# A change to a kernel

A Trainium2 kernel in Tile for eight cores. Each change is traced through the code before it is run; then its result is given, and at the end why.

## The inputs

From the reference program:

~~~python
D_MODEL = 1024
BATCH = 1
SEQ = 512
DEPTH = 1
GRID_W = 64
CTX_LEN = 256
D_CONV = 1024
CONV_WIDTH = 31
N_HEADS = 8
QK_NOPE = 128
QK_ROPE = 64
V_DIM = 128
Q_LORA = 384
KV_LORA = 256
ROPE_THETA = 10000.0
Q_BLOCK = 128
ATTN_SCALE = (QK_NOPE + QK_ROPE) ** -0.5
D_FF = ((8 * D_MODEL // 3 + 255) // 256) * 256
EPS = 1e-6
_OFF_Q = 2 * D_CONV
_OFF_KV = _OFF_Q + Q_LORA
_OFF_KR = _OFF_KV + KV_LORA
_OFF_GATE = _OFF_KR + QK_ROPE
D_IN = _OFF_GATE + 2 * D_MODEL
kernel_name = "hybrid_conformer_mla_dit_block"
_first_inputs = setup_float32
_narrow_inputs = setup_float32
~~~

The reference program's inputs, by name, type and shape, before any split over the cores:

~~~text
x: bfloat16 [1, 512, 1024]
c: bfloat16 [1, 1024]
ctx: bfloat16 [1, 256, 1024]
c_ctx: bfloat16 [1024]
w_mod: bfloat16 [1, 1024, 6144]
b_mod: bfloat16 [1, 6144]
g_mix: bfloat16 [1, 1024]
g_ffn: bfloat16 [1, 1024]
w_in: bfloat16 [1, 1024, 4800]
g_q: bfloat16 [1, 384]
g_kv: bfloat16 [1, 256]
w_uq: bfloat16 [1, 384, 1536]
w_ukv: bfloat16 [1, 256, 2048]
w_o_mla: bfloat16 [1, 1024, 1024]
w_dw: bfloat16 [1, 31, 1024]
b_dw: bfloat16 [1, 1024]
ln_g: bfloat16 [1, 1024]
ln_b: bfloat16 [1, 1024]
w_pw: bfloat16 [1, 1024, 1024]
w_out: bfloat16 [1, 1024, 1024]
w_13: bfloat16 [1, 1024, 5632]
w_2: bfloat16 [1, 2816, 1024]
g_final: bfloat16 [1024]
~~~

## The kernel

This version passes the check below.

~~~python
import numpy as np
import concourse.bass as bass
import concourse.tile as tile
from concourse import mybir
BF = mybir.dt.bfloat16
H = mybir.dt.float16
F32 = mybir.dt.float32
AF = mybir.ActivationFunctionType
OP = mybir.AluOpType
AX = mybir.AxisListType
G = [list(range(8))]
P = 128
EPS = 1e-6
SCALE = 192.0 ** -0.5
ALL = ("core_a", "core_b", "hbm")
def input_shard_spec():
    return {
        "x": (None, ("core_a", "core_b"), None), "ctx": (None, ("core_a", "core_b"), None),
        "b_dw": (None, ALL),
        "w_dw": (None, None, ALL), "w_uq": (None, None, ALL), "w_ukv": (None, None, ALL),
    }
def _tables():
    tok = np.arange(512)
    inv = 10000.0 ** (-np.arange(0, 32, 2, dtype=np.float64) / 32.0)
    ang = np.zeros((64, 512))
    sgn = np.zeros((64, 1))
    for i in range(64):
        pos = tok // 64 if i < 32 else tok % 64
        ang[i] = pos * inv[i % 16]
        sgn[i] = -1.0 if (i % 32) < 16 else 1.0
    cs = np.concatenate([np.cos(ang), np.sin(ang) * sgn], axis=0)
    perm = np.zeros((128, 128))
    for i in range(64):
        perm[i, i] = 1.0
        perm[i ^ 16, 64 + i] = 1.0
    dup = np.zeros((128, 128))
    for i in range(64):
        for a in (0, 64):
            for b in (0, 64):
                dup[a + i, b + i] = 1.0
    big = np.concatenate([np.eye(128), perm, dup, cs], axis=1).astype(np.float16)
    flags = np.zeros((8, 128, 4), np.float32)
    for r in range(8):
        m = 1.0 - r % 2
        flags[r, :, 0] = m
        flags[r, :, 1] = 1.0 - m
        flags[r, :, 2] = 1.0 / 384 if r % 2 == 0 else 1.0 / 256
    return big, flags.reshape(1024, 4)
def kernel(tc: tile.TileContext, ins: dict, outs: list) -> None:
    nc = tc.nc
    v, act, pe, gp, sp = nc.vector, nc.scalar, nc.tensor, nc.gpsimd, nc.sync
    from contextlib import ExitStack
    es = ExitStack()
    es.enter_context(nc.allow_non_contiguous_dma("strided weight slices"))
    es.enter_context(nc.allow_low_precision("16-bit activations"))
    big_np, flag_np = _tables()
    cdram = nc.inline_tensor(big_np, name="ctab")
    fdram = nc.inline_tensor(flag_np, name="ftab")
    pool = es.enter_context(tc.sbuf_pool(name="sb", bufs=1))
    share = {"wm01": "B", "h2E0": "B", "wag": "C", "h2E2": "C", "hxE": "A", "yE": "A",
             "wl": "E", "x1E": "E", "yn": "f0", "x2": "f0", "ye": "f1", "h2": "f1",
             "latEx": "L", "wm24": "L", "w2": "w2", "hE0": "kp", "hE1": "krr", "hE2": "kn", "hh0": "vv", "hh1": "xn", "hh2": "cn", "m1": "sg",
             "ot": "w_out", "accP": "m2", "accPb": "uc2", "tmp0": "f0", "tmp1": "f1", "tmp2": "xn", "tmp3": "cn", "riE": "ct", "h2E1": "xt", "h2s": "w_o_mla", "yE": "w_pw", "x1b": "diag"}
    def T(shape, dt, name):
        return pool.tile(shape, dt, name=name, tag=share.get(name, name))
    def xchg(dst, src, stream, pat="R p f -> S p R f", a2a=False):
        with tc.collective(replica_groups=G, shared_outs=[dst], sems=1, stream=stream) as cc:
            (recv,) = cc.sems
            kw = {"rearrange" if a2a else "repeat": pat}
            inc = cc.remote_dma_broadcast_einops(dst, src, remote_sem=recv, **kw)
            cc.wait_inc(recv, inc, acquire=[dst])
    class Group:
        def __init__(self, outs, stream):
            self.cm = tc.collective(replica_groups=G, shared_outs=outs, sems=len(outs), stream=stream)
            self.cc = self.cm.__enter__()
            self.sems = list(self.cc.sems)
        def send(self, dst, src, pat="R p f -> S p R f", a2a=False):
            kw = {"rearrange" if a2a else "repeat": pat}
            sem = self.sems.pop(0)
            inc = self.cc.remote_dma_broadcast_einops(dst, src, remote_sem=sem, **kw)
            self.cc.wait_inc(sem, inc, acquire=[dst])
        def close(self):
            self.cm.__exit__(None, None, None)
    A2A = "R p S f -> S p R f"
    row = lambda ap: ap.flatten().rearrange("(a b) -> a b", b=P)
    ms = tc.manual_schedule(engines={mybir.EngineType.PE, mybir.EngineType.Activation, mybir.EngineType.DVE, mybir.EngineType.SP, mybir.EngineType.Pool})
    es.enter_context(ms)
    I32 = mybir.dt.int32
    epst = T([P, 1], F32, "epst")
    c2 = T([P, 2, 8], BF, "c2")
    xt = T([P, 1024], BF, "xt")
    ct = T([64, 1024], BF, "ct")
    ctab = T([P, 896], H, "ctab")
    vecA = T([61, P], BF, "vecA")
    vecC = T([64, P], BF, "vecC")
    fl = T([P, 4], F32, "fl")
    ident, perm, dup, csq = ctab[:, 0:P], ctab[0:64, P:2 * P], ctab[:, 2 * P:3 * P], ctab[:, 384:896]
    sp.dma_start(out=xt[:], in_=ins["x"][0])
    act.dma_start(out=c2[:, 0, :], in_=ins["c"][0].rearrange("(p k) -> p k", p=P))
    act.dma_start(out=c2[:, 1, :], in_=ins["c_ctx"][:].rearrange("(p k) -> p k", p=P))
    act.dma_start(out=ct[:], in_=ins["ctx"][0])
    act.preload_act_table_set("natural_log_exp_and_others")
    pid = sp.partition_id()
    c_id = pid % 2
    wmv = ins["w_mod"][0].rearrange("(p k) c -> p k c", p=P)
    winv = ins["w_in"][0].rearrange("(k p) c -> p k c", p=P)
    wm01 = T([P, 8, 256], BF, "wm01")
    sp.dma_start(out=wm01[:], in_=wmv[:, :, bass.ds(pid * 256, 256)])
    sp.dma_start(out=vecA[0:48, :], in_=row(ins["b_mod"][:, :]))
    sp.dma_start(out=vecA[48:56, :], in_=row(ins["g_mix"][:, :]))
    sp.dma_start(out=vecA[56:59, :], in_=row(ins["g_q"][:, :]))
    sp.dma_start(out=vecA[59:61, :], in_=row(ins["g_kv"][:, :]))
    sp.dma_start(out=fl[:], in_=fdram[bass.ds(pid * P, P), :])
    wl = T([P, 8, 384], BF, "wl")
    for k in (0, 2):
        sp.dma_start(out=wl[:, k:k + 2], in_=winv[:, k:k + 2, bass.ds(2048 + c_id * 384, 384)])
    v.memset(epst[:], EPS)
    ones = T([P, P], BF, "ones")
    v.memset(ones[:], 1.0)
    ss = T([P, 2], F32, "ss")
    rs = T([P, 2], F32, "rs")
    v.memset(ss[:], 1.0)
    gt = T([P, 3], F32, "gt")
    v.memset(gt[:], 1.0)
    up = T([P, 542], BF, "up")
    gp.memset(up[:], 0.0)
    kp = T([P, 768], H, "kp")
    gp.memset(kp[64:128, 512:768], 0.0)
    pidv = v.partition_id()
    tv = pidv // 2
    cv = pidv % 2
    def rsqrt(dst, src, scale):
        act.activation(dst, src, AF.Ln, scale=scale, bias=epst[:])
        act.activation(dst, dst, AF.Exp, scale=-0.5)
    wz = T([P, 512], BF, "wz")
    v.memset(wz[:], 0.0)
    def warm(n, tag):
        w = pp.tile([P, 512], F32, name="wrm", tag=tag, bufs=1)
        for _ in range(n):
            pe.matmul(w[:], wz[:, 0:P], wz[:], start=True, stop=True)
    psA = tc.psum_pool(name="psA", bufs=1)
    pp = psA.__enter__()
    small = lambda shape, dt, name: pp.tile(shape, dt, name=name, tag="small", bufs=1)
    xn = T([P, 1024], H, "xn")
    cn = T([64, 1024], H, "cn")
    ce = T([P, 16], F32, "ce")
    c2f = c2[:].rearrange("p j k -> p (j k)")
    v.tensor_scalar(ce[:], c2f, -80.0, None, OP.max)
    act.activation(ce[:], ce[:], AF.Exp, scale=-1.0)
    act.dma_start(out=ctab[:], in_=cdram[:, :])
    v.scalar_tensor_tensor(xn[:], xt[:], 1.0, xt[:], OP.mult, OP.mult, accum_out=ss[:, 0:1])
    act.activation(rs[:, 0:1], ss[:, 0:1], AF.Ln, scale=1.0 / 1024, bias=epst[:])
    act.activation(rs[:, 0:1], rs[:, 0:1], AF.Exp, scale=-0.5)
    v.tensor_scalar(ce[:], ce[:], 1.0, None, OP.add)
    v.reciprocal(ce[:], ce[:])
    sc = T([P, 8, 2], BF, "sc")
    v.tensor_tensor(sc[:].rearrange("p k j -> p j k"), ce[:].rearrange("p (j k) -> p j k", j=2), c2[:], OP.mult)
    act.activation(cn[:], ct[:], AF.Square, accum_out=ss[0:64, 1:2])
    act.activation(rs[:, 1:2], ss[:, 1:2], AF.Ln, scale=1.0 / 1024, bias=epst[:])
    act.activation(rs[:, 1:2], rs[:, 1:2], AF.Exp, scale=-0.5)
    v.tensor_scalar(xn[:], xt[:], rs[:, 0:1], None, OP.mult)
    v.tensor_copy(wl[0:1, 4, 0:1], xn[0:1, 0:1])
    sp.dma_start(out=wl[:, 4:8], in_=winv[:, 4:8, bass.ds(2048 + c_id * 384, 384)])
    wag = T([P, 2, 8, P], BF, "wag")
    for i in (1, 0):
        sp.dma_start(out=wag[:, i], in_=winv[:, :, bass.ds(i * 1024 + pid * P, P)])
    warm(4, "lp0")
    mp = small([P, 4], F32, "mp")
    for h in range(2):
        for k in range(8):
            pe.matmul(mp[:, 2 * h:2 * h + 2], wm01[:, k, h * P:(h + 1) * P], sc[:, k, :], start=(k == 0), stop=(k == 7))
    md = T([P, 4], F32, "md")
    v.tensor_copy(md[:], mp[:])
    mdE = T([P, 8, 4], F32, "mdE")
    xchg(mdE[:], md[:], "m")
    v.tensor_scalar(cn[:], ct[:], rs[0:64, 1:2], None, OP.mult)
    sp.dma_start(out=vecC[0:31, :], in_=ins["w_dw"][0])
    sp.dma_start(out=vecC[31:32, :], in_=ins["b_dw"][:, :])
    for i, n in enumerate(["g_ffn", "ln_g", "ln_b"]):
        act.dma_start(out=vecC[32 + 8 * i:40 + 8 * i, :], in_=row(ins[n][:, :]))
    act.dma_start(out=vecC[56:64, :], in_=row(ins["g_final"][:]))
    idb = T([P, P], BF, "idb")
    v.tensor_copy(idb[:], ident)
    xTp = [pp.tile([P, 4, P], H, name=f"xTp{i}") for i in range(2)]
    cTp = [pp.tile([P, 5 - 2 * i, 64], H, name=f"cTp{i}") for i in range(2)]
    for k in range(8):
        pe.transpose(xTp[k // 4][:, k % 4, :], xn[:, k * P:(k + 1) * P], ident)
    vpA = small([P, 61], BF, "vpA")
    pe.transpose(vpA[:], vecA[:], idb[0:61, 0:61])
    vA = T([P, 61], F32, "vA")
    v.tensor_copy(vA[:], vpA[:])
    warm(2, "lp1")
    for k in range(8):
        pe.transpose(cTp[k // 5][:, k % 5, :], cn[:, k * P:(k + 1) * P], ctab[0:64, 0:64])
    warm(2, "lp2")
    b1 = T([P, 8], F32, "b1")
    v.tensor_scalar(b1[:], vA[:, 8:16], 1.0, None, OP.add)
    mdv = mdE[:].rearrange("p r (h j) -> p (r h) j", h=2)
    bc2 = lambda ap: ap.unsqueeze(2).broadcast_to([P, 8, 2])
    tA = T([P, 8, 2], F32, "tA")
    tB = T([P, 8, 2], F32, "tB")
    v.tensor_tensor(tA[:], mdv[:, 8:16, :], bc2(b1[:]), OP.add)
    v.tensor_tensor(tB[:], mdv[:, 0:8, :], bc2(vA[:, 0:8]), OP.add)
    v.tensor_tensor(tA[:], tA[:], bc2(vA[:, 48:56]), OP.mult)
    wuq = T([P, 3, 192], BF, "wuq")
    wukv = T([P, 2, 256], BF, "wukv")
    hx = T([P, 8, 192], H, "hx")
    hxo = T([P, 512], H, "hxo")
    hxE = T([P, 8, 512], H, "hxE")
    wg = T([P, 8, 256], BF, "wg")
    mod_v = lambda out, src, k, j: v.tensor_scalar(out, src, tA[:, k, j:j + 1], tB[:, k, j:j + 1], OP.mult, OP.add)
    mod_a = lambda out, src, k, j: act.activation(out, src, AF.Identity, scale=tA[:, k, j:j + 1], bias=tB[:, k, j:j + 1])
    gr = Group([hxE[:, :, 0:256], hxE[:, :, 256:512]], "h")
    def own_half(i):
        v.tensor_copy(hxo[:, 256 * i:256 * i + 256].rearrange("p (k f) -> p k f", k=4), hx[:, 4 * i:4 * i + 4, bass.ds(cv * 64, 64)])
        gr.send(hxE[:, :, 256 * i:256 * i + 256], hxo[:, 256 * i:256 * i + 256])
    for k in range(4):
        mod_v(hx[:, k, 0:128], xTp[0][:, k, :], k, 0)
        mod_a(hx[:, 4 + k, 0:128], xTp[1][:, k, :], 4 + k, 0)
    own_half(0)
    for k in range(5):
        mod_v(hx[:, k, 128:192], cTp[0][:, k, :], k, 1)
        if k < 3:
            mod_a(hx[:, 5 + k, 128:192], cTp[1][:, k, :], 5 + k, 1)
        if k == 1:
            own_half(1)
    gr.close()
    for w in (wuq[0:1, 0, 0:1], wukv[0:1, 0, 0:1], wg[0:1, 0, 0:1]):
        v.tensor_copy(w, hxo[0:1, 511:512])
    sp.dma_start(out=wukv[:], in_=ins["w_ukv"][0].rearrange("(k p) c -> p k c", p=P))
    sp.dma_start(out=wuq[:], in_=ins["w_uq"][0].rearrange("(k p) c -> p k c", p=P))
    sp.dma_start(out=wg[:, 0:4], in_=winv[:, 0:4, bass.ds(2752 + pid * 256, 256)])
    gs = T([P, 3], F32, "gs")
    v.tensor_copy(gt[:, 0:2], vA[:, 59:61])
    v.tensor_scalar(gt[:], gt[:], fl[:, 1:2], None, OP.mult)
    v.scalar_tensor_tensor(gs[:], vA[:, 56:59], fl[:, 0:1], gt[:], OP.mult, OP.add)
    hxv = hxE[:].rearrange("p r (k f) -> p k r f", k=8)
    lps = [pp.tile([P, 192], F32, name=f"lp{j}", tag=f"lp{j}") for j in range(3)]
    for k in (0, 1, 5, 2, 6, 3, 4, 7):
        for j in range(3):
            pe.matmul(lps[j][:], wl[:, k, j * P:(j + 1) * P], hx[:, k, :], start=(k == 0), stop=(k == 7))
    xrp = pp.tile([P, 8, P], BF, name="xrp", tag="cTp1")
    for k in range(8):
        pe.transpose(xrp[:, k, :], xt[:, k * P:(k + 1) * P], idb[:])
    lsq = T([P, 3, 192], BF, "lsq")
    act.activation(lsq[:, 0, :], lps[0][:], AF.Square)
    act.activation(lsq[:, 1, :], lps[1][:], AF.Square)
    act.activation(lsq[:, 2, :], lps[2][:], AF.Square, scale=fl[:, 0:1])
    lsp = small([P, 192], F32, "lsp")
    for j in range(3):
        pe.matmul(lsp[:], ones[:], lsq[:, j, :], start=(j == 0), stop=(j == 2))
    lr = T([P, 192], F32, "lr")
    lrh = T([P, 192], H, "lrh")
    lr2 = T([P, 192], H, "lr2")
    act.activation(lr[:], lsp[:], AF.Ln, scale=fl[:, 2:3], bias=epst[:])
    act.activation(lrh[:], lr[:], AF.Exp, scale=-0.5)
    lg = T([P, 3, 192], H, "lg")
    for j in range(3):
        v.tensor_scalar(lg[:, j, :], lps[j][:], gs[:, j:j + 1], None, OP.mult)
    latx = T([P, 3, 128], H, "latx")
    latc = T([P, 3, 64], H, "latc")
    latEx = T([P, 8, 384], H, "latEx")
    latEc = T([P, 8, 192], H, "latEc")
    v.tensor_scalar(lr2[:], lrh[:], fl[:, 0:1], fl[:, 1:2], OP.mult, OP.add)
    gr = Group([latEx[:], latEc[:]], "l")
    for dst, e, c0, c1 in ((latx, latEx, 0, 128), (latc, latEc, 128, 192)):
        v.tensor_tensor(dst[:, 0:2, :], lg[:, 0:2, c0:c1], lrh[:, c0:c1].unsqueeze(1).broadcast_to([P, 2, c1 - c0]), OP.mult)
        v.tensor_tensor(dst[:, 2, :], lg[:, 2, c0:c1], lr2[:, c0:c1], OP.mult)
        gr.send(e[:], dst[:].rearrange("p j f -> p (j f)"))
    gr.close()
    us = T([P, 8, 128], BF, "us")
    attE = T([P, 8, 64], BF, "attE")
    gE = T([P, 8, 128], H, "gE")
    md2E = T([P, 32], F32, "md2E")
    gr = Group([us[:, :, 0:64], md2E[:].rearrange("p (r f) -> p r f", r=8), attE[:], gE[:]], "c")
    lvx = latEx[:].rearrange("p (t g) (j f) -> p g j t f", g=2, j=3)
    lvc = latEc[:].rearrange("p (t g) (j f) -> p g j t f", g=2, j=3)
    act.preload_act_table_set("exp_and_others")
    wsq = {n: T([P, 8, 1024], BF, n) for n in ("w_o_mla", "w_pw", "w_out")}
    wm24 = T([P, 8, 512], BF, "wm24")
    w13 = T([P, 8, 2, 384], BF, "w13")
    w2 = T([P, 22, 512], BF, "w2")
    f0 = nc.s_assert_within(pid * 384 - ((pid + 1) // 8) * 256, 0, 2432)
    pieces = {"wg": (wg[0:1, 4, 0:1], wg[:, 4:8], winv[:, 4:8, bass.ds(2752 + pid * 256, 256)]),
              "m24a": (wm24[0:1, 0, 0:1], wm24[:, 0:4], wmv[:, 0:4, bass.ds(2048 + pid * 512, 512)]),
              "m24b": (wm24[0:1, 4, 0:1], wm24[:, 4:8], wmv[:, 4:8, bass.ds(2048 + pid * 512, 512)])}
    for a_, n in (("o", "w_o_mla"), ("p", "w_pw"), ("t", "w_out")):
        wv = ins[n][0].rearrange("(k p) c -> p k c", p=P)
        for i in range(4):
            pieces[f"{a_}{i}"] = (wsq[n][0:1, 2 * i, 0:1], wsq[n][:, 2 * i:2 * i + 2, :], wv[:, 2 * i:2 * i + 2, :])
    w13v = ins["w_13"][0].rearrange("(k p) (h c) -> p k h c", p=P, h=2)
    for i, (k0, k1) in enumerate(((0, 4), (4, 6), (6, 8))):
        for h in range(2):
            pieces[f"f{2 * i + h}"] = (w13[0:1, k0, h, 0:1], w13[:, k0:k1, h, :], w13v[:, k0:k1, h, bass.ds(f0, 384)])
    w2v = ins["w_2"][0].rearrange("(t p) c -> p t c", p=P)
    for m in range(3):
        for i, ts in enumerate((slice(m, m + 10, 3), slice(m + 12, m + 19, 3))):
            for h in range(2):
                pieces[f"d{4 * m + 2 * i + h}"] = (w2[0:1, ts.start, h * 256:h * 256 + 1], w2[:, ts, h * 256:h * 256 + 256],
                                                  w2v[:, ts, bass.ds(c_id * 256 + h * 512, 256)])
    for h in range(2):
        pieces[f"d{12 + h}"] = (w2[0:1, 21, h * 256:h * 256 + 1], w2[:, 21, h * 256:h * 256 + 256], w2v[:, 21, bass.ds(c_id * 256 + h * 512, 256)])
    g, dst, sr = pieces.pop("o1")
    for k in range(2):
        pieces[f"o1{'ab'[k]}"] = (wsq["w_o_mla"][0:1, 2 + k, 0:1], dst[:, k], sr[:, k])
    def load(src, names, gates=9):
        for i, n in enumerate(names.split()):
            g, dst, sr = pieces.pop(n)
            if i < gates:
                v.tensor_copy(g, src)
            sp.dma_start(out=dst, in_=sr)
    load(latc[0:1, 0, 0:1], "wg p0")
    xres = T([P, 8, 64], BF, "xres")
    v.tensor_copy(xres[:], xrp[:, :, bass.ds(cv * 64, 64)])
    gps = pp.tile([P, 512], F32, name="gps", tag="xTp0")
    aps = pp.tile([P, 512], F32, name="aps", tag="xTp1")
    sg = T([P, 512], F32, "sg")
    sgt = T([P, 8, 2, 64], H, "sgt")
    for w, p in ((wag[:, 1], gps), (wag[:, 0], aps)):
        for k in range(8):
            pe.matmul(p[:], w[:, k, :], hxv[:, k], start=(k == 0), stop=(k == 7))
        if p is gps:
            vpC = small([P, 64], BF, "vpC")
            pe.transpose(vpC[:], vecC[:], idb[0:64, 0:64])
            act.activation(sg[:], gps[:], AF.Tanh, scale=0.5)
    vC = T([P, 64], F32, "vC")
    v.tensor_copy(vC[:], vpC[:])
    hw = T([P, 31], F32, "hw")
    v.tensor_scalar(hw[:], vC[:, 0:31], 0.5, None, OP.mult)
    lnh = T([P, 16], F32, "lnh")
    v.tensor_scalar(lnh[:], vC[:, 40:56], 0.5, None, OP.mult)
    wur = T([P, 3, 128], BF, "wur")
    v.tensor_copy(wur[:, :, 0:64], wuq[:, :, 128:192])
    for s in range(2):
        for h in range(2):
            d0, s0 = 64 + s * 32 + h * 16, 128 + s * 32 + (1 - h) * 16
            v.tensor_copy(wur[:, :, d0:d0 + 16], wuq[:, :, s0:s0 + 16])
    diag = T([P, 31, P], BF, "diag")
    TA, TD = range(20, 27), range(27, 31)
    for j in range(20):
        if j % 3 == 2:
            act.activation(diag[:, j, :], idb[:], AF.Copy, scale=hw[:, j:j + 1])
        else:
            (gp if j % 3 == 0 and j < 12 else v).tensor_scalar(diag[:, j, :], idb[:], hw[:, j:j + 1], None, OP.mult)
    v.scalar_tensor_tensor(up[:, 15:527], sg[:], 1.0, aps[:], OP.add, OP.mult)
    psA.__exit__(None, None, None)
    psB = tc.psum_pool(name="psB", bufs=1, reuse_waits="tile")
    pp = psB.__enter__()
    PS = lambda: pp.tile([P, 512], F32, name="ps", tag="ps", bufs=2)
    PSS = lambda: pp.tile([P, 1024], F32, name="S", tag="S", bufs=2)
    accP = T([P, 512], F32, "accP")
    accPb = T([P, 512], BF, "accPb")
    tmps = [T([P, 512], F32, f"tmp{i}") for i in range(4)]
    def prod(i):
        j = TA[i]
        act.activation((accP if i == 0 else tmps[i % 4])[:], up[:, j:j + 512], AF.Copy, scale=hw[:, j:j + 1])
        if i:
            gp.tensor_tensor((accPb if i == 6 else accP)[:], accP[:], tmps[i % 4][:], OP.add)
    for i in range(3):
        prod(i)
    cps = []
    def conv(j0, j1):
        for j in range(j0, j1):
            pe.matmul(cps[0][:], diag[:, j, :], up[:, j:j + 512], start=(j == 0), stop=False)
    qn = T([P, 512], H, "qn")
    qr = T([P, 512], H, "qr")
    kn = T([P, 768], H, "kn")
    krr = T([P, 768], H, "krr")
    vv = T([P, 6, P], H, "vv")
    ckv = T([P, 2, 256], H, "ckv")
    p0 = PS()
    pe.matmul(p0[:], perm, lvx[0:64, 1, 2, :, :], start=True, stop=True)
    v.tensor_tensor(kp[:, 0:512], p0[:], csq, OP.mult)
    load(kp[0:1, 0:1], "p1")
    p3 = PS()
    for j in range(3):
        pe.matmul(p3[:], wur[:, j, :], lvx[:, 0, j, :, :], start=(j == 0), stop=(j == 2))
    v.scalar_tensor_tensor(qr[:], p3[:], SCALE, csq, OP.mult, OP.mult)
    v.tensor_copy(kp[0:64, 512:768].rearrange("p (t f) -> p t f", t=4), lvc[0:64, 1, 2, :, :])
    p1 = PSS()
    for j in range(2):
        pe.matmul(p1[:, 0:512], wukv[:, j, 0:128], lvx[:, 1, j, :, :], start=(j == 0), stop=(j == 1))
    for j in range(2):
        pe.matmul(p1[:, 512:768], wukv[:, j, 0:128], lvc[:, 1, j, :, :], start=(j == 0), stop=(j == 1))
    act.activation(kn[:], p1[:, 0:768], AF.Copy)
    prod(3)
    p5 = PSS()
    pe.matmul(p5[:, 0:512], dup, kp[:, 0:512], start=True, stop=True)
    pe.matmul(p5[:, 512:768], dup, kp[:, 512:768], start=True, stop=True)
    p2 = PS()
    for j in range(3):
        pe.matmul(p2[:], wuq[:, j, 0:128], lvx[:, 0, j, :, :], start=(j == 0), stop=(j == 2))
    act.activation(qn[:], p2[:], AF.Copy, scale=SCALE)
    v.tensor_copy(krr[:, 0:512], p5[:, 0:512])
    v.tensor_copy(krr[:, 512:768], p5[:, 512:768])
    v.tensor_copy(ckv[:].rearrange("p j (t f) -> p j t f", t=4), lvc[:, 1, 0:2, :, :])
    load(qr[0:1, 0:1], "p2 p3")
    cps.append(pp.tile([P, 512], F32, name="cp", tag="cp"))
    p6 = PSS()
    for t in range(6):
        for j in range(2):
            lhs = lvx[:, 1, j, t, :] if t < 4 else ckv[:, j, (t - 4) * P:(t - 3) * P]
            pe.matmul(p6[:, t * P:(t + 1) * P], lhs, wukv[:, j, 128:256], start=(j == 0), stop=(j == 1))
    act.activation(vv[:].rearrange("p t d -> p (t d)"), p6[:, 0:768], AF.Copy)
    gps2 = {}
    def gates(h, k0, k1):
        if k0 == 0:
            gps2[h] = pp.tile([P, 512], F32, name="gp", tag="cp") if h == 2 else PSS()
        for k in range(k0, k1):
            pe.matmul(gps2[h][:, 0:512], wg[:, k, h * P:(h + 1) * P], hxv[:, k], start=(k == 0), stop=(k == 7))
    def sigm(h):
        act.activation(sgt[:, :, h, :], gps2[h][:, 0:512].rearrange("p (s f) -> p s f", s=8), AF.Tanh, scale=0.5)
    accD = T([P, 512], F32, "accD")
    def tap(eng, acc, j, first):
        if first:
            eng.tensor_scalar(acc[:], up[:, j:j + 512], hw[:, j:j + 1], None, OP.mult)
        else:
            eng.scalar_tensor_tensor(acc[:], up[:, j:j + 512], hw[:, j:j + 1], acc[:], OP.mult, OP.add)
    att = T([P, 512], BF, "att")
    nm = T([P, 4], F32, "nm")
    sm = T([P, 4], F32, "sm")
    Ss, prs, pTs = {}, {}, {}
    def scores(t):
        qs = slice(t * P, (t + 1) * P)
        S = Ss[t] = PSS()
        for n0, n1 in ((0, 512), (512, 768)):
            pe.matmul(S[:, n0:n1], qn[:, qs], kn[:, n0:n1], start=True, stop=False)
            pe.matmul(S[:, n0:n1], qr[:, qs], krr[:, n0:n1], start=False, stop=True)
    def smax(t):
        v.reduce_max(nm[:, t:t + 1], Ss[t][:, 0:768], axis=AX.X, negate=True)
        prs[t] = pool.tile([P, 768], H, name="pr", tag="pr", bufs=3)
        act.activation(prs[t][:], Ss[t][:, 0:768], AF.Exp, bias=nm[:, t:t + 1], accum_out=sm[:, t:t + 1])
    def snorm(t):
        v.reciprocal(sm[:, t:t + 1], sm[:, t:t + 1])
        v.tensor_scalar(prs[t][:], prs[t][:], sm[:, t:t + 1], None, OP.mult)
    def trans(t):
        pT = pp.tile([P, 6, P], H, name="pT", tag="pT", bufs=1)
        for j in range(6):
            pe.transpose(pT[:, j, :], prs[t][:, j * P:(j + 1) * P], ident)
        pTs[t] = pool.tile([P, 6, P], H, name="pTs", tag="pTs", bufs=2)
        act.activation(pTs[t][:], pT[:], AF.Copy)
    os = {}
    def values(t, part=None):
        if part is not True:
            os[t] = PS()
            for j in range(6):
                pe.matmul(os[t][:, 0:P], vv[:, j, :], pTs[t][:, j, :], start=(j == 0), stop=(j == 5))
        if part is not False:
            v.tensor_copy(att[:, t * P:(t + 1) * P], os[t][:, 0:P])
    B64 = lambda ap, n=8: ap.unsqueeze(1).broadcast_to([P, n, 64])
    K2 = [slice(0, 4), slice(4, 8)]
    uc = T([P, 512], BF, "uc")
    mean = T([P, 64], F32, "mean")
    msq = T([P, 64], F32, "msq")
    var = T([P, 64], F32, "var")
    rstd = T([P, 64], F32, "rstd")
    yn = T([P, 8, 64], F32, "yn")
    ye = T([P, 8, 64], F32, "ye")
    yv = T([P, 8, 64], BF, "yv")
    lnk = lambda c, i: lnh[:, c + 4 * i:c + 4 * i + 4].unsqueeze(2).broadcast_to([P, 4, 64])
    def ln_step(n, i):
        b, op = ((B64(rstd[:], 4), OP.mult), (lnk(0, i), OP.mult), (lnk(8, i), OP.add))[n]
        v.tensor_tensor(yn[:, K2[i]], yn[:, K2[i]], b, op)
    prod(4)
    scores(0)
    smax(0)
    scores(1)
    prod(5)
    load(nm[0:1, 0:1], "m24a")
    smax(1)
    load(nm[0:1, 1:2], "m24b")
    prod(6)
    conv(0, 6)
    tap(v, accD, TD[0], True)
    tap(v, accD, TD[1], False)
    scores(2)
    snorm(0)
    load(sm[0:1, 0:1], "o0")
    act.preload_act_table_set("natural_log_exp_and_others")
    smax(2)
    conv(6, 11)
    snorm(1)
    load(sm[0:1, 1:2], "o1a", 1)
    tap(v, accD, TD[2], False)
    tap(v, accD, TD[3], False)
    conv(11, 20)
    pe.matmul(cps[0][:], idb[:], accPb[:], start=False, stop=True)
    v.scalar_tensor_tensor(uc[:], cps[0][:], vC[:, 31:32], accD[:], OP.add, OP.add)
    gr.send(us[:, :, 0:64], uc[:].rearrange("p (s f) -> p s f", s=8), A2A, True)
    load(uc[0:1, 0:1], "o1b o2 o3", 1)
    trans(0)
    scores(3)
    smax(3)
    trans(1)
    values(0)
    mp2 = pp.tile([P, 512], F32, name="mp2", tag="cp")
    for q in range(4):
        for k in range(8):
            pe.matmul(mp2[:, q:q + 1], wm24[:, k, q * P:(q + 1) * P], sc[:, k, 0:1], start=(k == 0), stop=(k == 7))
    md2 = T([P, 4], F32, "md2")
    gates(0, 0, 1)
    v.tensor_tensor(us[:, :, 64:128], us[:, :, 0:64], us[:, :, 0:64], OP.mult)
    load(us[0:1, 0, 64:65], "t0 t1 t2")
    stp = PS()
    for k in range(8):
        pe.matmul(stp[:, 0:128], ones[:], us[:, k, :], start=(k == 0), stop=(k == 7))
    snorm(2)
    trans(2)
    values(1, False)
    v.tensor_scalar(mean[:], stp[:, 0:64], 1.0 / 1024, None, OP.mult)
    v.tensor_tensor(msq[:], mean[:], mean[:], OP.mult)
    v.scalar_tensor_tensor(var[:], stp[:, 64:128], 1.0 / 1024, msq[:], OP.mult, OP.subtract)
    v.tensor_scalar(var[:], var[:], 0.0, None, OP.max)
    for i in range(2):
        gp.tensor_tensor(yn[:, K2[i]], us[:, K2[i], 0:64], B64(mean[:], 4), OP.subtract)
    rsqrt(rstd[:], var[:], 1.0)
    values(1, True)
    snorm(3)
    gates(0, 1, 8)
    act.preload_act_table_set("exp_and_others")
    trans(3)
    values(2, False)
    gates(1, 0, 4)
    for n in range(3):
        for i in range(2):
            ln_step(n, i)
    values(2, True)
    values(3, False)
    gates(1, 4, 8)
    for i in range(2):
        act.activation(ye[:, K2[i]], yn[:, K2[i]], AF.Tanh)
        v.scalar_tensor_tensor(yv[:, K2[i]], ye[:, K2[i]], 1.0, yn[:, K2[i]], OP.add, OP.mult)
    values(3, True)
    v.tensor_copy(md2[:], mp2[:, 0:4])
    gr.send(attE[:], att[:].rearrange("p (s f) -> p s f", s=8), A2A, True)
    sigm(0)
    sigm(1)
    gr.send(gE[:], sgt[:].rearrange("p s h f -> p s (h f)"), A2A, True)
    load(sgt[0:1, 7, 1, 63:64], "t3 f0 f1")
    act.preload_act_table_set("natural_log_exp_and_others")
    gr.send(md2E[:].rearrange("p (r f) -> p r f", r=8), md2[:])
    gr.close()
    def proj(w, rhs, ms, alloc=None):
        p = (alloc or PS)()
        for i, m in enumerate(ms):
            for k in range(8):
                pe.matmul(p[:, i * 64:(i + 1) * 64], w[:, k, m * P:(m + 1) * P], rhs[:, k, :], start=(k == 0), stop=(k == 7))
        return p[:, 0:len(ms) * 64].rearrange("p (m f) -> p m f", f=64)
    gv = gE[:].rearrange("p r (h f) -> p (r h) f", h=2)
    m1 = T([P, 8, 64], F32, "m1")
    m2 = T([P, 8, 64], F32, "m2")
    mg = T([P, 8, 64], BF, "mg")
    yc = proj(wsq["w_pw"], yv, range(8), PSS)
    v.scalar_tensor_tensor(m2[:], gv[:, 0:8, :], 1.0, yc, OP.add, OP.mult)
    load(m2[0:1, 0, 0:1], "f2 f3", 1)
    for k0, k1 in ((0, 4), (4, 6), (6, 8)):
        ks = slice(k0, k1)
        ym = proj(wsq["w_o_mla"], attE, range(k0, k1), PSS if k0 == 0 else PS)
        v.scalar_tensor_tensor(m1[:, ks], gv[:, 8 + k0:8 + k1, :], 1.0, ym, OP.add, OP.mult)
        v.tensor_tensor(mg[:, ks], m2[:, ks], m1[:, ks], OP.add)
    mod = T([P, 32], F32, "mod")
    v.tensor_tensor(mod[:], md2E[:], vA[:, 16:48], OP.add)
    mx2 = T([P, 8], F32, "mx2")
    v.tensor_scalar(mx2[:], mod[:, 0:8], 0.5, None, OP.mult)
    A2 = T([P, 8], F32, "A2")
    v.scalar_tensor_tensor(A2[:], mod[:, 16:24], 1.0, vC[:, 32:40], OP.add, OP.mult)
    x1 = T([P, 8, 64], F32, "x1")
    x1q = T([P, 8, 64], BF, "x1q")
    sh = T([P, 8], BF, "sh")
    v.tensor_copy(sh[:], mod[:, 8:16])
    QS = [(0, 4), (4, 6), (6, 8)]
    hb = [T([P, (k1 - k0) * 64], BF, f"hb{i}") for i, (k0, k1) in enumerate(QS)]
    h2E = [T([P, 8, (k1 - k0) * 64], BF, f"h2E{i}") for i, (k0, k1) in enumerate(QS)]
    riE = T([P, 8, 64], F32, "riE")
    gr = Group([e[:] for e in h2E] + [riE[:]], "x0")
    for i, (k0, k1) in enumerate(QS):
        n = k1 - k0
        xo = (PSS if i < 2 else PS)()
        pe.matmul(xo[:, 0:n * 64], wz[:, 0:P], wz[:, 0:n * 64], start=True, stop=False)
        for k in range(8):
            for m in range(k0, k1):
                pe.matmul(xo[:, (m - k0) * 64:(m - k0 + 1) * 64], wsq["w_out"][:, k, m * P:(m + 1) * P], mg[:, k, :], start=False, stop=(k == 7 and m == k1 - 1))
        for k in range(k0, k1):
            c = slice((k - k0) * 64, (k - k0 + 1) * 64)
            v.scalar_tensor_tensor(x1[:, k], xo[:, c], mx2[:, k:k + 1], xres[:, k], OP.mult, OP.add)
            act.activation(hb[i][:, c], x1[:, k], AF.Copy, scale=A2[:, k:k + 1])
            if k == 7:
                load(x1[0:1, 7, 0:1], "f4 f5", 1)
        gr.send(h2E[i][:], hb[i][:])
    act.activation(x1q[:], x1[:], AF.Square)
    bwt = pp.tile([P, 12], F32, name="bw", tag="cp")
    bws = [bwt[:, 0:6], bwt[:, 6:12]]
    bwh = T([P, 6], F32, "bwh")
    bwS = T([P, 6], F32, "bwS")
    MC = [(0, 128), (128, 256), (256, 384)]
    def bias(i):
        k0, k1 = QS[i]
        for m, (m0, m1_) in enumerate(MC):
            for h in range(2):
                for k in range(k0, k1):
                    pe.matmul(bws[i][:, 2 * m + h:2 * m + h + 1], w13[:, k, h, m0:m1_], sh[:, k:k + 1], start=(k == k0), stop=(k == k1 - 1))
    bias(0)
    warm(4, "pT")
    bias(1)
    v.tensor_copy(bwh[:], bws[0])
    v.tensor_tensor(bwh[:], bwh[:], bws[1], OP.add)
    rp = PS()
    for k in range(8):
        pe.matmul(rp[:, 0:64], ones[:], x1q[:, k, :], start=(k == 0), stop=(k == 7))
    ri = T([P, 64], F32, "ri")
    rsqrt(ri[:], rp[:, 0:64], 1.0 / 1024)
    gr.send(riE[:], ri[:])
    gr.close()
    load(ri[0:1, 0:1], "d0 d1 d2 d3 d4 d5 d6 d7", 1)
    x1b = T([P, 4, 2, 256], BF, "x1b")
    act.preload_act_table(AF.Silu)
    for t in range(4):
        act.activation(x1b[:, t].rearrange("p c (h f) -> p c h f", h=2), x1[:].rearrange("p (h c j) f -> p c h (j f)", h=2, c=2), AF.Copy)
    psB.__exit__(None, None, None)
    psC = tc.psum_pool(name="psC", bufs=1, reuse_waits="tile")
    pp = psC.__enter__()
    ab = {m: [pp.tile([P, 512], F32, name=f"ab{m}{h}", tag=f"b{2 * m + h}") for h in range(2)] for m in (2, 0, 1)}
    rvs = [h2E[i][:].rearrange("p r (k f) -> p k r f", k=k1 - k0) for i, (k0, k1) in enumerate(QS)]
    h2s = T([P, 8, 8, 64], BF, "h2s")
    def hidden(m):
        m0, m1_ = MC[m]
        if m == 0:
            bw2 = pp.tile([P, 6], F32, name="bw2", tag="s1p")
            bws.append(bw2[:])
        steps = [(h, k) for h in range(2) for k in range(8)] if m == 2 else [(h, k) for i in range(3) for h in range(2) for k in range(*QS[i])]
        for h, k in steps:
            i = (k >= 4) + (k >= 6)
            if (m, h, k) == (0, 0, 6):
                bias(2)
            pe.matmul(ab[m][h][0:m1_ - m0, :], w13[:, k, h, m0:m1_], h2s[:, k] if m == 2 else rvs[i][:, k - QS[i][0]],
                      start=(k == 0), stop=(k == 7))
    rif = riE[:].rearrange("p r f -> p (r f)")
    def scaled(eng, ks):
        for k in ks:
            i = (k >= 4) + (k >= 6)
            eng.tensor_tensor(h2s[:, k], rvs[i][:, k - QS[i][0]], riE[:], OP.mult)
    hidden(0)
    v.tensor_tensor(bwS[:], bwh[:], bws[2], OP.add)
    hidden(1)
    scaled(v, (0, 1))
    scaled(gp, (4, 5, 6, 7))
    hE = [T([P, 8, 128], BF, f"hE{m}") for m in range(3)]
    x1E = T([P, 8, 256], BF, "x1E")
    gr = Group([hE[0][:], hE[1][:], x1E[:], hE[2][:]], "x1")
    for m, (m0, m1_) in enumerate(MC):
        n = m1_ - m0
        ta = pool.tile([P, 512], F32, name="ta", tag="accD", bufs=1)
        tb = pool.tile([P, 512], F32, name="tb", tag="m2", bufs=1)
        sa = pool.tile([P, 512], BF, name="sa", tag="sa", bufs=1)
        if m < 2:
            v.tensor_tensor(ta[0:n], ab[m][0][0:n, :], rif[0:n], OP.mult)
            v.tensor_tensor(tb[0:n], ab[m][1][0:n, :], rif[0:n], OP.mult)
        else:
            ta, tb = ab[m]
        act.activation(sa[0:n], ta[0:n, :], AF.Silu, bias=bwS[0:n, 2 * m:2 * m + 1])
        hh = T([P, 4, 2, 128], BF, f"hh{m}")
        r4 = lambda ap: ap.rearrange("p (t f) -> p t f", t=4)
        v.scalar_tensor_tensor(hh[0:n, :, 0, :], r4(tb[0:n, :]), bwS[0:n, 2 * m + 1:2 * m + 2], r4(sa[0:n]), OP.add, OP.mult)
        v.tensor_copy(hh[0:n, :, 1, :], hh[0:n, :, 0, :])
        gr.send(hE[m][0:n], hh[0:n].rearrange("p t c f -> p (t c) f"), A2A, True)
        if m == 0:
            load(hh[0:1, 0, 1, 0:1], "d8 d9 d10 d11 d12 d13", 1)
            scaled(v, (2, 3))
            hidden(2)
        if m == 1:
            gr.send(x1E[:], x1b[:].rearrange("p t c f -> p (t c) f"), A2A, True)
        if m == 2:
            act.preload_act_table_set("natural_log_exp_and_others")
    gr.close()
    x1P = T([P, 2, 4, 64], BF, "x1P")
    v.tensor_copy(x1P[:].rearrange("p c k f -> p c (k f)"), x1E[:, bass.ds(2 * tv, 2), :])
    m5s = T([P, 4], F32, "m5s")
    gf = T([P, 4], F32, "gf")
    v.tensor_copy(m5s[:].rearrange("p (h j) -> p h j", h=2), mod[:, 24:32].rearrange("p (h e) -> p h e", h=2)[:, :, bass.ds(2 * cv, 2)])
    v.tensor_copy(gf[:].rearrange("p (h j) -> p h j", h=2), vC[:, 56:64].rearrange("p (h e) -> p h e", h=2)[:, :, bass.ds(2 * cv, 2)])
    z = [pp.tile([P, P], F32, name=f"z{j}", tag=f"b{j}") for j in range(4)]
    TILES = [range(7), range(8), (0, 1, 2, 3, 4, 5, 7)]
    def down(j, m0, m1_):
        for m in range(m0, m1_):
            for r in TILES[m]:
                t = 3 * r + m if r < 7 else 19 + m
                pe.matmul(z[j][:], w2[:, t, j * P:(j + 1) * P], hE[m][:, r, :], start=(t == 0), stop=(m == 2 and r == 7))
    x2 = T([P, 4, P], F32, "x2")
    x2q = T([P, 4, P], BF, "x2q")
    yf = T([P, 4, P], BF, "yf")
    s1p = pp.tile([P, 1], F32, name="s1p", tag="s1p")
    yp = [pp.tile([P, n, P], BF, name=f"yp{i}", tag=t) for i, (n, t) in enumerate(((1, "yp"), (1, "b4"), (1, "b5"), (1, "b0")))]
    ys = T([P, 512], BF, "ys")
    yE = T([P, 8, 512], BF, "yE")
    s1 = T([P, 1], F32, "s1")
    s1E = T([P, 8, 1], F32, "s1E")
    gr = Group([yE[:, :, 0:P], yE[:, :, P:2 * P], s1E[:], yE[:, :, 2 * P:3 * P], yE[:, :, 3 * P:]], "x2")
    def resid(j):
        v.scalar_tensor_tensor(x2[:, j].rearrange("p (c f) -> p c f", c=2), z[j][:].rearrange("p (c f) -> p c f", c=2),
                               m5s[:, j:j + 1], x1P[:, :, j, :], OP.mult, OP.add)
    def scale(j):
        act.activation(yf[:, j], x2[:, j], AF.Copy, scale=gf[:, j:j + 1])
    def square(j):
        if j < 3:
            gp.tensor_tensor(x2q[:, j], x2[:, j], x2[:, j], OP.mult)
        else:
            act.activation(x2q[:, j], x2[:, j], AF.Square)
    def sums(j):
        pe.matmul(s1p[:], x2q[:, j], ones[:, 0:1], start=(j == 0), stop=(j == 3))
    def turn(j):
        pe.transpose(yp[j][:, 0, :], yf[:, j], idb[:])
        v.tensor_copy(ys[:, j * P:(j + 1) * P], yp[j][:, 0, :])
    def send(j):
        gr.send(yE[:, :, j * P:(j + 1) * P], ys[:, j * P:(j + 1) * P])
    for j, m in ((0, 0), (1, 0), (0, 1), (1, 1), (2, 0), (2, 1), (3, 0), (0, 2)):
        down(j, m, m + 1)
    resid(0)
    scale(0)
    square(0)
    down(3, 1, 2)
    down(1, 2, 3)
    resid(1)
    turn(0)
    send(0)
    scale(1)
    square(1)
    down(2, 2, 3)
    resid(2)
    scale(2)
    square(2)
    down(3, 2, 3)
    resid(3)
    turn(1)
    send(1)
    square(3)
    scale(3)
    for j in range(3):
        sums(j)
    turn(2)
    sums(3)
    v.tensor_copy(s1[:], s1p[:])
    gr.send(s1E[:], s1[:])
    send(2)
    turn(3)
    send(3)
    gr.close()
    fr = T([P, 4], F32, "fr")
    v.reduce_sum(fr[:], s1E[:].rearrange("p (t c) o -> p t (c o)", c=2), axis=AX.X)
    rsqrt(fr[:], fr[:], 1.0 / 1024)
    ot = T([P, 4, 1024], BF, "ot")
    ov = outs[0][0].rearrange("(t p) d -> p t d", p=P)
    for i in range(2):
        c = slice(256 * i, 256 * i + 256)
        d = slice(512 * i, 512 * i + 512)
        for t in (0, 3, 1, 2):
            src = yE[:, 2 * t:2 * t + 2, c]
            dst = ot[:, t, d].rearrange("p (c f) -> p c f", c=2)
            if t == 3:
                act.activation(dst, src, AF.Copy, scale=fr[:, t:t + 1])
            else:
                v.tensor_scalar(dst, src, fr[:, t:t + 1], None, OP.mult)
        for t in (0, 1, 3, 2):
            sp.dma_start(out=ov[:, t, d], in_=ot[:, t, d])
    psC.__exit__(None, None, None)
    es.close()
~~~

## The check

Each version is built for the chip and then run in the instruction-level simulator with its race detector on. The run must end, and the outputs must be finite and agree with the reference within bounds. A version can fail by a data race, a semaphore race, a deadlock, NaN or inf, wrong values, a read of memory that it has not written, or a refusal by the build. The simulator fills memory that was never written with NaN and refuses most reads of bytes that still belong to an earlier tile. Tile gives a tile its slot at its first write; tiles of one tag take their slots in the order in which the code first writes them, while other ready work may be reordered; a deadlock over slots is found when the kernel is built.

## Change 1, to the kernel above

~~~diff
--- before.py
+++ after.py
@@ -59,7 +59,7 @@
     pool = es.enter_context(tc.sbuf_pool(name="sb", bufs=1))
     share = {"wm01": "B", "h2E0": "B", "wag": "C", "h2E2": "C", "hxE": "A", "yE": "A",
              "wl": "E", "x1E": "E", "yn": "f0", "x2": "f0", "ye": "f1", "h2": "f1",
-             "latEx": "L", "wm24": "L", "w2": "w2", "hE0": "kp", "hE1": "krr", "hE2": "kn", "hh0": "vv", "hh1": "xn", "hh2": "cn", "m1": "sg",
+             "latEx": "L", "wm24": "E", "w2": "w2", "hE0": "kp", "hE1": "krr", "hE2": "kn", "hh0": "vv", "hh1": "xn", "hh2": "cn", "m1": "sg",
              "ot": "w_out", "accP": "m2", "accPb": "uc2", "tmp0": "f0", "tmp1": "f1", "tmp2": "xn", "tmp3": "cn", "riE": "ct", "h2E1": "xt", "h2s": "w_o_mla", "yE": "w_pw", "x1b": "diag"}
     def T(shape, dt, name):
         return pool.tile(shape, dt, name=name, tag=share.get(name, name))
@@ -309,7 +309,7 @@
             if i < gates:
                 v.tensor_copy(g, src)
             sp.dma_start(out=dst, in_=sr)
-    load(latc[0:1, 0, 0:1], "wg p0")
+    load(latc[0:1, 0, 0:1], "m24a m24b")
     xres = T([P, 8, 64], BF, "xres")
     v.tensor_copy(xres[:], xrp[:, :, bass.ds(cv * 64, 64)])
     gps = pp.tile([P, 512], F32, name="gps", tag="xTp0")
@@ -336,8 +336,8 @@
             d0, s0 = 64 + s * 32 + h * 16, 128 + s * 32 + (1 - h) * 16
             v.tensor_copy(wur[:, :, d0:d0 + 16], wuq[:, :, s0:s0 + 16])
     diag = T([P, 31, P], BF, "diag")
-    TA, TD = range(20, 27), range(27, 31)
-    for j in range(20):
+    TA, TD = range(19, 27), range(27, 31)
+    for j in range(19):
         if j % 3 == 2:
             act.activation(diag[:, j, :], idb[:], AF.Copy, scale=hw[:, j:j + 1])
         else:
@@ -355,7 +355,7 @@
         j = TA[i]
         act.activation((accP if i == 0 else tmps[i % 4])[:], up[:, j:j + 512], AF.Copy, scale=hw[:, j:j + 1])
         if i:
-            gp.tensor_tensor((accPb if i == 6 else accP)[:], accP[:], tmps[i % 4][:], OP.add)
+            gp.tensor_tensor((accPb if i == 7 else accP)[:], accP[:], tmps[i % 4][:], OP.add)
     for i in range(3):
         prod(i)
     cps = []
@@ -371,7 +371,7 @@
     p0 = PS()
     pe.matmul(p0[:], perm, lvx[0:64, 1, 2, :, :], start=True, stop=True)
     v.tensor_tensor(kp[:, 0:512], p0[:], csq, OP.mult)
-    load(kp[0:1, 0:1], "p1")
+    load(kp[0:1, 0:1], "wg p0")
     p3 = PS()
     for j in range(3):
         pe.matmul(p3[:], wur[:, j, :], lvx[:, 0, j, :, :], start=(j == 0), stop=(j == 2))
@@ -387,6 +387,14 @@
     p5 = PSS()
     pe.matmul(p5[:, 0:512], dup, kp[:, 0:512], start=True, stop=True)
     pe.matmul(p5[:, 512:768], dup, kp[:, 512:768], start=True, stop=True)
+    mp2 = pp.tile([P, 4], F32, name="mp2", tag="cp")
+    md2 = T([P, 4], F32, "md2")
+    def shifts(k0, k1):
+        if k0 == 0:
+            pe.matmul(mp2[:], wz[:, 0:P], wz[:, 0:4], start=True, stop=False)
+        for k in range(k0, k1):
+            for q in range(4):
+                pe.matmul(mp2[:, q:q + 1], wm24[:, k, q * P:(q + 1) * P], sc[:, k, 0:1], start=False, stop=(k == 7 and q == 3))
     p2 = PS()
     for j in range(3):
         pe.matmul(p2[:], wuq[:, j, 0:128], lvx[:, 0, j, :, :], start=(j == 0), stop=(j == 2))
@@ -394,8 +402,8 @@
     v.tensor_copy(krr[:, 0:512], p5[:, 0:512])
     v.tensor_copy(krr[:, 512:768], p5[:, 512:768])
     v.tensor_copy(ckv[:].rearrange("p j (t f) -> p j t f", t=4), lvc[:, 1, 0:2, :, :])
-    load(qr[0:1, 0:1], "p2 p3")
-    cps.append(pp.tile([P, 512], F32, name="cp", tag="cp"))
+    load(qr[0:1, 0:1], "p1")
+    shifts(0, 4)
     p6 = PSS()
     for t in range(6):
         for j in range(2):
@@ -464,11 +472,14 @@
     prod(4)
     scores(0)
     smax(0)
+    shifts(4, 8)
+    v.tensor_copy(md2[:], mp2[:])
+    cps.append(pp.tile([P, 512], F32, name="cp", tag="cp"))
     scores(1)
     prod(5)
-    load(nm[0:1, 0:1], "m24a")
+    load(nm[0:1, 0:1], "p2")
     smax(1)
-    load(nm[0:1, 1:2], "m24b")
+    load(nm[0:1, 1:2], "p3")
     prod(6)
     conv(0, 6)
     tap(v, accD, TD[0], True)
@@ -476,6 +487,7 @@
     scores(2)
     snorm(0)
     load(sm[0:1, 0:1], "o0")
+    prod(7)
     act.preload_act_table_set("natural_log_exp_and_others")
     smax(2)
     conv(6, 11)
@@ -483,7 +495,7 @@
     load(sm[0:1, 1:2], "o1a", 1)
     tap(v, accD, TD[2], False)
     tap(v, accD, TD[3], False)
-    conv(11, 20)
+    conv(11, 19)
     pe.matmul(cps[0][:], idb[:], accPb[:], start=False, stop=True)
     v.scalar_tensor_tensor(uc[:], cps[0][:], vC[:, 31:32], accD[:], OP.add, OP.add)
     gr.send(us[:, :, 0:64], uc[:].rearrange("p (s f) -> p s f", s=8), A2A, True)
@@ -493,11 +505,6 @@
     smax(3)
     trans(1)
     values(0)
-    mp2 = pp.tile([P, 512], F32, name="mp2", tag="cp")
-    for q in range(4):
-        for k in range(8):
-            pe.matmul(mp2[:, q:q + 1], wm24[:, k, q * P:(q + 1) * P], sc[:, k, 0:1], start=(k == 0), stop=(k == 7))
-    md2 = T([P, 4], F32, "md2")
     gates(0, 0, 1)
     v.tensor_tensor(us[:, :, 64:128], us[:, :, 0:64], us[:, :, 0:64], OP.mult)
     load(us[0:1, 0, 64:65], "t0 t1 t2")
@@ -531,7 +538,6 @@
         act.activation(ye[:, K2[i]], yn[:, K2[i]], AF.Tanh)
         v.scalar_tensor_tensor(yv[:, K2[i]], ye[:, K2[i]], 1.0, yn[:, K2[i]], OP.add, OP.mult)
     values(3, True)
-    v.tensor_copy(md2[:], mp2[:, 0:4])
     gr.send(attE[:], att[:].rearrange("p (s f) -> p s f", s=8), A2A, True)
     sigm(0)
     sigm(1)
~~~

### Trace

1. The hunks, in order.
- `share`: `wm24` moves from tag `L` (with `latEx`) to tag `E` (with `wl` and `x1E`).
- `load(latc…)` now loads `m24a m24b`, not `wg p0`.
- `TA` becomes `range(19, 27)` and the diag loop `range(19)`.
- `accPb` is written at `i == 7`.
- `load(kp…)` takes `wg p0`.
- `mp2` ([P, 4], tag `cp`), `md2` and `shifts` are defined ahead of `p2`.
- `load(qr…)` takes `p1`; `cps.append` leaves; `shifts(0, 4)` enters before `p6`.
- After `smax(0)`: `shifts(4, 8)`, the `md2` copy and `cps.append`. The `nm` loads take `p2` and `p3`.
- `prod(7)` enters before the table preload; `conv(11, 19)` replaces `conv(11, 20)`.
- The old `mp2` block and the late `md2` copy go.

2. Space. `wl` is 8·384·2 = 6144 B, `wm24` 8·512·2 = 8192 B, `x1E` 8·256·2 = 4096 B and `latEx` 8·384·2 = 6144 B. Tag `E` goes from 6144 to 8192 and tag `L` from 8192 to 6144. The net growth is 0 bytes. `md2`, `accPb` and the `tmps` keep their sizes.

3. Could tag `E` deadlock or be overwritten early? First writes run `wl` (DMA for k = 0, 2), then `wm24` (the gate `v.tensor_copy(wm24[0:1, 0, 0:1], latc…)`), then `x1E` (in group `x1`). The only readers of `wl` are the `lps` matmuls, written before the `lsq` and `lg` lines. `latc`, the gate's source, is itself computed from `lg`, which reads all of `lps`, so the matmuls are finished when the gate may run. The DVE gate waits on earlier work only, and no PE instruction ahead of it waits on that gate. The slot turnover has no cycle.

4. Does `x1E` land on live `wm24`? The last reads of `wm24` are in `shifts(4, 8)`, before `scores(1)`. Group `x1` opens after `hidden(1)`, far later on the PE queue, and `x1E` takes the slot through Tile's release of `wm24`, which depends on those matmuls. Its peers write it as a declared `shared_outs` entry, so acquisition precedes the remote write. This closes.

5. Are all of `wm24`'s bytes written before being read? Piece `m24a` covers k 0:4 and `m24b` covers k 4:8, each 512 columns from `2048 + pid*512`; the last core ends at 2048 + 3584 + 512 = 6144. Each gate is one element inside the DMA's range, so the DMA follows it as a write after a write. `shifts(0, 4)` reads k 0..3 and `shifts(4, 8)` k 4..7. Full coverage.

6. Is any piece popped twice or too late? The order is `m24a m24b`, `wg p0`, `p1`, `p2`, `p3`, `o0`, `o1a`, and so on; each name appears once. The second half of `wg` is first read in `gates(0, 1, 8)`, and `w_pw` in `yc`, both after their loads. The gate sources `kp`, `qr` and `nm` columns are written just before their loads.

7. The accumulation in `mp2`. At k0 = 0 a matmul with `wz[:, 0:P]` and `wz[:, 0:4]` (bf16, both zeroed by memset) and `start=True` writes zeros to columns 0..3. First trip k = 0, q = 0: `start=False` adds into column 0, whose bit is set. Middle trip k = 4, q = 0: the bit must still be set after `p6` and `scores(0)`. Those write tags `S`, in other banks, and the Trainium skill's PSUM page says `first_mm` clears only the bank that holds its output. Last trip k = 7, q = 3 carries `stop=True`. Columns 0..2 have no stop of their own; the same page states that `last_mm` has no observable effect on hardware. The sums are complete over eight k.

8. Tag `cp` in PSUM, one buffer. Banks: `ps` 2, `S` 2·2 = 4, `cp` 1, `pT` 1, total 8. First writes: `mp2` in `shifts(0, 4)`, then `cps[0]` in `conv(0, 6)`, then `bw`. `conv`'s first matmul waits for the `md2` copy to release `mp2`. On DVE that copy stands behind `reduce_max` for t = 0, which needs `scores(0)`; it needs `shifts(4, 8)`. All of these precede `conv` on PE, and `shifts(4, 8)` needs only the DMA whose gate is much earlier. No cycle. PE writes and the DVE read of that bank are ordered by the data dependence. `cps.append` runs before the first `conv`, so `cps[0]` exists.

9. Does moving `mp2` earlier hit a live `psA` bank? `reuse_waits="tile"` makes the new tile wait for the old tiles there; the last `psA` reader is the `up` operation on DVE, earlier than every psB instruction. This closes.

10. Taps. Diag holds 0..18; `conv` runs 0:6, 6:11, 11:19; `prod(0..7)` takes 19..26; `accD` takes 27..30. That makes 19 + 8 + 4 = 31, each once. `prod(6)` now adds into `accP`, and `prod(7)` writes `accPb` from `tmps[3]`. `tmps[3]` was last read by Pool in `prod(3)`; ACT's rewrite waits for it. `diag[:, 19]` is neither written nor read. Calls are `prod(0..2)`, 3, 4, 5, 6, 7, so none is missed.

11. Is `accPb` ready and are slots kept? The `idb` matmul follows `conv(11, 19)`, after `prod(7)` in program order, so it waits on Pool's add. `yn` in tag `f0` and `hh2` in tag `cn` are first written later than `prod(7)`. ACT's Copy sits before the table preload, as `prod(6)` did; the ScalarE page says copy is in every set. Pool's operands are all SBUF, which is legal.

12. `md2`, `sc` and the group. `sc` is written long before `shifts`. `md2` is written once and sent last in group `c`; the send order `us`, `attE`, `gE`, `md2E` is unaltered, so four semaphores match four sends.

13. Weighing: no fault emerged. The riskiest new access is the split accumulation in `mp2`, sharing tag `cp` with the convolution sum. It is closed by `v.tensor_copy(md2[:], mp2[:])` standing before `conv(0, 6)`, and by the zeroing matmul. The forecast is that the version passes.

Verdict before the run: it passes the check (chance of passing: 88 in 100).

### Result

The version passed the check.

## Why change 1 passed

A near version deadlocked:

~~~text
concourse.bass_interp.DeadlockException: Deadlock detected!
Tile wm24_362 (needed by I-392, InstTensorCopy from kernel.py::310) is waiting for a slot of tag 'L' of pool 'sb' (bufs=1); all of that tag's slots are held by latEx_337.
If the tiles on a line above must be live at the same time, raise bufs= for their tag or give some of them another tag.
Core 0, ins I-393, InstDMACopy from kernel.py::311 deadlocked waiting for instruction I-392, InstTensorCopy from kernel.py::310 to complete in instruction I-393
Core 0, ins I-394, InstTensorCopy from kernel.py::310 deadlocked waiting for instruction I-392, InstTensorCopy from kernel.py::310 to start in instruction I-394
[cut]
~~~

From that version to this one:

~~~diff
--- before.py
+++ after.py
@@ -60,5 +60,5 @@
     share = {"wm01": "B", "h2E0": "B", "wag": "C", "h2E2": "C", "hxE": "A", "yE": "A",
              "wl": "E", "x1E": "E", "yn": "f0", "x2": "f0", "ye": "f1", "h2": "f1",
-             "latEx": "L", "wm24": "L", "w2": "w2", "hE0": "kp", "hE1": "krr", "hE2": "kn", "hh0": "vv", "hh1": "xn", "hh2": "cn", "m1": "sg",
+             "latEx": "L", "wm24": "E", "w2": "w2", "hE0": "kp", "hE1": "krr", "hE2": "kn", "hh0": "vv", "hh1": "xn", "hh2": "cn", "m1": "sg",
              "ot": "w_out", "accP": "m2", "accPb": "uc2", "tmp0": "f0", "tmp1": "f1", "tmp2": "xn", "tmp3": "cn", "riE": "ct", "h2E1": "xt", "h2s": "w_o_mla", "yE": "w_pw", "x1b": "diag"}
     def T(shape, dt, name):
~~~

The move could most easily have broken at the early gate. `load(latc[0:1, 0, 0:1], "m24a m24b")` makes a DVE copy into `wm24` the tile's first write, and it takes a slot in a tag with one buffer. The change puts `"wm24": "E"`, so the slot it needs is that of `wl`. The only compute readers of `wl` are the `lps` matmuls. `lg` reads all of `lps`, and `latc`, the gate's source, is computed from `lg`, so every reader of `wl` is finished before the gate's data exists.

The near version differs in that one entry, `"wm24": "L"`. Its message says `wm24_362`, needed by I-392, waits for tag 'L', held by `latEx_337`. `latEx` is read through `lvx` by `p0`, `p3`, `p1`, `p2` and `p6`, all written later. `p3` also needs `wur`, copied on DVE behind the gate, so the gate waits on work queued behind itself. The printed lines of the message name the slot, I-393 and I-394; the rest of the cycle is cut and is likely this one.

In the kernel before the change, tag `L` was safe because `load(nm[0:1, 0:1], "m24a")` stood after `p6`. The deciding rule has two halves: a slot is taken at the first write, as the check states, and Tile frees it only after all accessors of the tile that holds it. The message shows such a wait but does not state the second half.

On a chip. No chip run of this version is shown, and a pass in the simulator leaves that open.

The trace in hindsight. Step 3 decided it: it named the readers of `wl` and showed through `lg` and `latc` that they precede the gate. It did not test what the old tag, still holding `latEx`, would have done; the near version supplies that.

Step 6 is false in "the gate sources `kp`, `qr` and `nm` columns are written just before their loads": only `kp` and `nm` column 1 are. `qr` is written before `p1`, `p5` and `p2`, and `nm` column 0 before `shifts(4, 8)`. The order is still safe.

The run settles, for the simulator, the `cp` turnover of step 8, the split sum of step 7 and the taps of step 10.

To carry over. When a gated load of a single-buffer tile is moved earlier, check that every reader of the tile still holding its slot is finished before the gate, and that none depends on work queued behind the gate on the same engine.
